# A change to a kernel

A Trainium2 kernel in Tile for eight cores. Each change is traced through the code before it is run; then its result is given, and at the end why.

## The inputs

From the reference program:

~~~python
D_MODEL = 2048
BATCH = 1
SEQ = 256
DEPTH = 2
GRID_W = 64
CTX_LEN = 256
N_MLA_HEADS = 8
Q_RANK = 512
KV_RANK = 256
QK_NOPE = 128
QK_ROPE = 64
V_HEAD = 128
QK_HEAD = QK_NOPE + QK_ROPE
ATTN_SCALE = QK_HEAD ** -0.5
MLA_IN = Q_RANK + KV_RANK + QK_ROPE
MLA_OUT = N_MLA_HEADS * V_HEAD
Q_BLOCK = 128
ROPE_AXIS = QK_ROPE // 2
ROPE_FREQS = ROPE_AXIS // 2
ROPE_THETA = 10000.0
POOL_WIDTH = D_MODEL // 2
POOL_WINDOWS = (2, 4, 8, 16)
POOL_GROUPS = len(POOL_WINDOWS)
POOL_GROUP = POOL_WIDTH // POOL_GROUPS
IN_WIDTH = MLA_IN + POOL_WIDTH
EVEN_MIX_WIDTH = MLA_OUT + POOL_WIDTH
FOURIER_GROUPS = 4
FOURIER_GROUP = D_MODEL // FOURIER_GROUPS
D_FF = 4 * D_MODEL
EPS = 1e-6
N_EVEN = (DEPTH + 1) // 2
N_ODD = DEPTH // 2
kernel_name = 'hybrid_mla_pool_fourier_dit'
_drawn_inputs = setup_float32
def setup_float32(seed: int = 0) -> dict:
    key = jax.random.key(0)
    ks = jax.random.split(key, 20)
    def nrm(k, shape, scale):
        return jax.random.normal(k, shape, jnp.float32) * scale
    return {
        'x': nrm(ks[0], (BATCH, SEQ, D_MODEL), 1.0),
        'c': nrm(ks[1], (BATCH, D_MODEL), 1.0),
        'ctx': nrm(ks[2], (BATCH, CTX_LEN, D_MODEL), 1.0),
        'c_ctx': nrm(ks[3], (D_MODEL,), 1.0),
        'w_mod': nrm(ks[4], (DEPTH, D_MODEL, 6 * D_MODEL), 0.5 * D_MODEL ** -0.5),
        'b_mod': nrm(ks[5], (DEPTH, 6 * D_MODEL), 0.02),
        'norm1': 1.0 + nrm(ks[6], (DEPTH, D_MODEL), 0.05),
        'norm2': 1.0 + nrm(ks[7], (DEPTH, D_MODEL), 0.05),
        'w_in': nrm(ks[8], (N_EVEN, D_MODEL, IN_WIDTH), D_MODEL ** -0.5),
        'q_norm': 1.0 + nrm(ks[9], (N_EVEN, Q_RANK), 0.05),
        'w_uq': nrm(ks[10], (N_EVEN, Q_RANK, N_MLA_HEADS * QK_HEAD), Q_RANK ** -0.5),
        'kv_norm': 1.0 + nrm(ks[11], (N_EVEN, KV_RANK), 0.05),
        'w_ukv': nrm(ks[12], (N_EVEN, KV_RANK, N_MLA_HEADS * (QK_NOPE + V_HEAD)), KV_RANK ** -0.5),
        'w_pool': nrm(ks[13], (N_EVEN, POOL_GROUPS, POOL_GROUP, POOL_GROUP), POOL_GROUP ** -0.5),
        'pool_scale': 1.0 + nrm(ks[14], (N_EVEN, POOL_WIDTH), 0.1),
        'w_out_even': nrm(ks[15], (N_EVEN, EVEN_MIX_WIDTH, D_MODEL), EVEN_MIX_WIDTH ** -0.5),
        'w_out_odd': nrm(ks[16], (N_ODD, D_MODEL, D_MODEL), D_MODEL ** -0.5),
        'w_mlp1': nrm(ks[17], (DEPTH, D_MODEL, D_FF), D_MODEL ** -0.5),
        'w_mlp2': nrm(ks[18], (DEPTH, D_FF, D_MODEL), D_FF ** -0.5),
        'final_norm': 1.0 + nrm(ks[19], (D_MODEL,), 0.05),
    }
def setup_float32(seed=0):
    import zlib
    import numpy as np
    out = dict(_drawn_inputs(seed))
    spreads = {}
    factors = {'ctx': 5.174,
     'norm1': 3.855,
     'q_norm': 8.0,
     'w_uq': 2.997,
     'kv_norm': 8.0,
     'pool_scale': 2.755,
     'norm2': 4.68}
    for name, (base, spread) in spreads.items():
        noise = np.random.default_rng([zlib.crc32(name.encode()), seed]).standard_normal(out[name].shape)
        drawn = base * np.exp(spread * noise) if base else spread * noise
        out[name] = __import__('jax').numpy.asarray(drawn.astype(out[name].dtype))
    for name, factor in factors.items():
        out[name] = (out[name] * factor).astype(out[name].dtype)
    return out
def setup_inputs():
    return {k: jnp.asarray(v).astype(jnp.bfloat16) for k, v in setup_float32(0).items()}
~~~

## The kernel

This version passes the check below. Lines that stand in the diff are not repeated here, as marked.

~~~python
import numpy as np
import concourse.bass as bass
import concourse.tile as tile
from concourse import mybir
BF = mybir.dt.bfloat16
F16 = mybir.dt.float16
U16 = mybir.dt.uint16
F32 = mybir.dt.float32
A = mybir.AluOpType
AF = mybir.ActivationFunctionType
AX = mybir.AxisListType
ALL8 = ("core_a", "core_b", "hbm")
GROUPS = [list(range(8))]
EPS = 1e-6
SCALE = 192.0 ** -0.5
def input_shard_spec():
    return {
        "w_mlp1": (None, None, ALL8),
        "w_mlp2": (None, None, ALL8),
        "w_out_even": (None, None, ALL8),
        "w_out_odd": (None, None, ALL8),
        "w_uq": (None, None, ALL8),
        "w_ukv": (None, None, ALL8),
        "w_pool": (None, ("core_a", "core_b"), None, "hbm"),
        "pool_scale": (None, ALL8),
        "norm1": (None, ALL8),
        "norm2": (None, ALL8),
        "final_norm": (ALL8,),
    }
def _tables():
    n = np.arange(256)
    row, col = n // 64, n % 64
    inv = 10000.0 ** (-2.0 * np.arange(16) / 32)
    ang = np.stack([row[:, None] * inv, col[:, None] * inv], 1)
    ang = np.broadcast_to(ang[:, :, None, :], (256, 2, 2, 16)).reshape(256, 64)
    cosT, sinT = np.cos(ang).T, np.sin(ang).T
    cs_q = np.concatenate([cosT, sinT], 0)
    cs_k = np.concatenate([cosT, sinT], 1)
    ab = np.zeros((64, 256))
    for m in range(64):
        ab[m, m] = ab[m, 64 + m] = 1.0
        a, h, f = m // 32, (m // 16) % 2, m % 16
        if h == 0:
            src, s = a * 32 + 16 + f, -1.0
        else:
            src, s = a * 32 + f, 1.0
        ab[src, 128 + m] = ab[src, 192 + m] = s
    mt = np.zeros((8, 256, 256))
    for r in range(8):
        w = (2, 4, 8, 16)[r // 2]
        for t in range(256):
            lo, hi = max(0, t - w // 2), min(256, t + w // 2)
            mt[r, lo:hi, t] += 1.0 / (hi - lo)
# ... lines 54 to 60 stand in the diff
def kernel(tc, ins, outs):
    nc = tc.nc
    out = outs[0]
    mm, act, vec = nc.tensor.matmul, nc.scalar.activation, nc.vector
    cs_q, cs_k, ab, mt, dft, dfs = _tables()
    f16 = lambda v, nm: nc.inline_tensor(np.ascontiguousarray(v).astype(np.float16), name=nm)
    d_csq, d_csk, d_ab = f16(cs_q, "t_csq"), f16(cs_k, "t_csk"), f16(ab, "t_ab")
    d_mt, d_dft, d_dfs = f16(mt, "t_mt"), f16(dft, "t_dft"), f16(dfs, "t_dfs")
    d_id16 = f16(np.eye(128), "t_id16")
    d_id32 = nc.inline_tensor(np.eye(128, dtype=np.float32), name="t_id32")
    pid = nc.sync.partition_id()
    ld = nc.sync.dma_start
    lds = nc.scalar.dma_start
    def gather(dst, src, pat="R p c -> S p R c"):
        with tc.collective(replica_groups=GROUPS, shared_outs=[dst], sems=1) as cc:
            (r,) = cc.sems
# ... lines 77 to 82 stand in the diff
    ):
        P_mm = lambda shape=(128, 512), dt=F32: psp.tile(list(shape), dt, name="mm", tag="mm", bufs=4)
        P_acc = lambda shape=(128, 512), dt=F32: psp.tile(list(shape), dt, name="acc", tag="acc", bufs=2)
        P_tp = lambda shape=(128, 512), dt=F32: psp.tile(list(shape), dt, name="tp", tag="tp", bufs=2)
        id32 = pp.tile([128, 128], F32, name="id32")
        id16 = pp.tile([128, 128], F16, name="id16")
        idb = pp.tile([128, 128], BF, name="idb")
        ones32 = pp.tile([128, 128], F32, name="ones32")
        ones16 = pp.tile([128, 128], F16, name="ones16")
        onesb = pp.tile([128, 8], BF, name="onesb")
        epst = pp.tile([128, 1], F32, name="epst")
        vec.memset(ones32[:], 1.0)
        vec.memset(ones16[:], 1.0)
        vec.memset(onesb[:], 1.0)
        vec.memset(epst[:], EPS)
        CC = pp.tile([128, 2, 16], BF, name="CC")
        lds(out=CC[:, 0, :], in_=ins["c"][0, :].rearrange("(p k) -> p k", p=128))
        lds(out=CC[:, 1, :], in_=ins["c_ctx"][:].rearrange("(p k) -> p k", p=128))
        lds(out=id16[:], in_=d_id16[:, :])
        lds(out=id32[:], in_=d_id32[:, :])
        vec.tensor_copy(idb[:], id32[:])
        SC = pp.tile([128, 16, 2], F16, name="SC")
        for s in range(2):
            act(SC[:, :, s], CC[:, s, :], AF.Silu)
        VR = pp.tile([128, 128], BF, name="VR")
        vec.memset(VR[:], 0.0)
        V = pp.tile([128, 48], F32, name="V")
# ... lines 110 to 119 stand in the diff
            for b in range(2):
                ld(out=VR[l * 12 + b * 6:l * 12 + b * 6 + 6, :],
                   in_=bsrc[:, bass.ds(pid, 1), b, :].rearrange("j r p -> j (r p)"))
        lds(out=VR[24:28, :], in_=ins["norm1"].rearrange("l (b p) -> (l b) p", b=2))
        lds(out=VR[28:32, :], in_=ins["norm2"].rearrange("l (b p) -> (l b) p", b=2))
        lds(out=VR[32:34, :], in_=ins["final_norm"].rearrange("(b p) -> b p", b=2))
        lds(out=VR[34:35, :], in_=ins["pool_scale"][:, :])
        lds(out=VR[35:39, :], in_=ins["q_norm"].rearrange("o (b p) -> (o b) p", b=4))
        lds(out=VR[39:41, :], in_=ins["kv_norm"].rearrange("o (b p) -> (o b) p", b=2))
        vps = P_tp((128, 128), BF)
        nc.tensor.transpose(vps[:], VR[:], idb[:])
        vec.tensor_copy(V[:], vps[:, 0:48])
# ... lines 132 to 159 stand in the diff
            ld(out=WL[:, q * 8:q * 8 + 8, :], in_=wi[:, q * 8:q * 8 + 8, bass.ds(pid * 128, 128)])
        WP = s1.tile([128, 16, 256], BF, name="WP")
        for q in range(4):
            ld(out=WP[:, q * 4:q * 4 + 4, :], in_=wi[:, q * 4:q * 4 + 4, bass.ds((pid // 2) * 256 + 832, 256)])
        WUQ = s1.tile([128, 4, 192], BF, name="WUQ")
        ld(out=WUQ[:], in_=ins["w_uq"][0].rearrange("(c p) n -> p c n", p=128))
        WUK = s1.tile([128, 2, 256], BF, name="WUK")
        ld(out=WUK[:], in_=ins["w_ukv"][0].rearrange("(c p) n -> p c n", p=128))
        WPO = s1.tile([128, 2, 128], BF, name="WPO")
        ld(out=WPO[:], in_=ins["w_pool"][0, 0].rearrange("(c p) n -> p c n", p=128))
        MT = s1.tile([128, 2, 256], F16, name="MT")
        ld(out=MT[:], in_=d_mt[bass.ds(pid, 1), :, :].rearrange("r (c p) t -> p (r c) t", p=128))
        CSQ = s1.tile([128, 256], F16, name="CSQ")
        ld(out=CSQ[:], in_=d_csq[:, :])
        CSK = s1.tile([64, 512], F16, name="CSK")
        ld(out=CSK[:], in_=d_csk[:, :])
        AB = s1.tile([64, 256], F16, name="AB")
        ld(out=AB[:], in_=d_ab[:, :])
        XO = s1.tile([128, 2, 256], BF, name="XO")
        ld(out=XO[:], in_=ins["x"][0].rearrange("(t p) n -> p t n", p=128)[:, :, bass.ds(pid * 256, 256)])
# ... lines 180 to 194 stand in the diff
                    kk = hh * 8 + k
                    nc.tensor.transpose(tp[:, k, :], xn[:, kk * 128:(kk + 1) * 128], id16[:])
                dst = HT[:, hh * 8:hh * 8 + 8, i * 128:(i + 1) * 128]
                if hh == 0:
                    vec.tensor_copy(dst, tp[:])
                else:
                    nc.scalar.copy(dst, tp[:])
        x0T = pp.tile([128, 2, 256], F32, name="x0T")
        tpo = P_tp((128, 2, 256), BF)
        for b in range(2):
            for t in range(2):
                nc.tensor.transpose(tpo[:, b, t * 128:(t + 1) * 128], XO[:, t, b * 128:(b + 1) * 128], idb[:])
        vec.tensor_copy(x0T[:], tpo[:])
        psL = P_acc()
        for k in range(16):
            R, b = k // 2, k % 2
            for s in range(2):
                hsl = HT[:, k, s * 256:(s + 1) * 256]
                a_, sh_ = R1[:, R, s * 4 + b:s * 4 + b + 1], R1[:, R, s * 4 + 2 + b:s * 4 + 3 + b]
                if k % 4 == 3:
                    act(hsl, hsl, AF.Identity, scale=a_, bias=sh_)
                else:
                    vec.tensor_scalar(hsl, hsl, a_, sh_, A.mult, A.add)
            mm(psL[:], lhsT=WL[:, k, :], rhs=HT[:, k, :], start=k == 0, stop=k == 15)
# ... lines 219 to 226 stand in the diff
            wv = WQ[:, c, 128:192].rearrange("p (a h f) -> p a h f", a=2, h=2)
            wr = WQ[:, c, 192:256].rearrange("p (a h f) -> p a h f", a=2, h=2)
            vec.tensor_scalar(wr[:, :, 0, :], wv[:, :, 1, :], -1.0, None, A.mult)
            vec.tensor_copy(wr[:, :, 1, :], wv[:, :, 0, :])
        WK = s1.tile([128, 2, 256], F16, name="WK")
        for c in range(2):
            vec.tensor_scalar(WK[:, c, :], WUK[:, c, :], V[:, 39 + c:40 + c], None, A.mult)
        pl = s1.tile([128, 2, 256], F16, name="pl")
        for t in range(2):
            ps = P_mm((128, 256))
            for k in range(16):
                mm(ps[:], lhsT=HT[:, k, t * 128:(t + 1) * 128], rhs=WP[:, k, :], start=k == 0, stop=k == 15)
            vec.tensor_copy(pl[:, t, :], ps[:])
        pld = s1.tile([128, 2, 256], F16, name="pld")
        for b in range(2):
            ps = P_mm((128, 256))
            for t in range(2):
                mm(ps[:], lhsT=pl[:, t, b * 128:(b + 1) * 128], rhs=MT[:, t, :], start=t == 0, stop=t == 1)
            vec.tensor_copy(pld[:, b, :], ps[:])
        pyS = s1.tile([128, 256], F16, name="pyS")
        ps = P_mm((128, 256))
# ... lines 248 to 255 stand in the diff
        nrm = P_tp((128, 6))
        for kb in range(4):
            for c in range(2):
                mm(nrm[:, kb:kb + 1], lhsT=sqk[:, c, kb * 128:(kb + 1) * 128], rhs=onesb[:, 0:1], start=c == 0, stop=c == 1)
        for qb in range(2):
            for c in range(4):
                mm(nrm[:, 4 + qb:5 + qb], lhsT=sqL[:, c, qb * 128:(qb + 1) * 128], rhs=onesb[:, 0:1], start=c == 0, stop=c == 3)
        rr = s1.tile([128, 6], F32, name="rr")
        act(rr[:, 0:4], nrm[:, 0:4], AF.Sqrt, scale=1.0 / 256, bias=epst[:])
        act(rr[:, 4:6], nrm[:, 4:6], AF.Sqrt, scale=1.0 / 512, bias=epst[:])
        vec.reciprocal(rr[:], rr[:])
        qsc = s1.tile([128, 2], F32, name="qsc")
        vec.tensor_scalar(qsc[:], rr[:, 4:6], SCALE, None, A.mult)
        dg = s1.tile([128, 4, 128], F16, name="dg")
        rkb = P_mm()
        for kb in range(4):
            vec.tensor_scalar(dg[:, kb, :], id16[:], rr[:, kb:kb + 1], None, A.mult)
            mm(rkb[:, kb * 128:(kb + 1) * 128], lhsT=ones16[:], rhs=dg[:, kb, :], start=True, stop=True)
        rkS = s1.tile([128, 512], F32, name="rkS")
        nc.scalar.copy(rkS[:], rkb[:])
        t12 = s1.tile([64, 2, 256], F16, name="t12")
        for h in range(2):
            vec.tensor_tensor(t12[:, h, :], latR[0:64, 6, 0:256], CSK[:, h * 256:(h + 1) * 256], A.mult)
        psk = P_mm()
        mm(psk[:, 0:256], lhsT=AB[:, 0:128], rhs=t12[:, 0, :], start=True, stop=False)
        mm(psk[:, 0:256], lhsT=AB[:, 128:256], rhs=t12[:, 1, :], start=False, stop=True)
        mm(psk[:, 256:512], lhsT=AB[:, 0:128], rhs=latR[0:64, 6, 256:512], start=True, stop=True)
        krD = s1.tile([128, 512], F16, name="krD")
        nc.scalar.copy(krD[:], psk[:])
        qnT = s1.tile([128, 2, 256], F16, name="qnT")
        for h in range(2):
            ps = P_mm((128, 256))
            for c in range(4):
                mm(ps[:], lhsT=WQ[:, c, h * 128:(h + 1) * 128], rhs=latR[:, c, 0:256], start=c == 0, stop=c == 3)
            if h == 0:
                vec.tensor_copy(qnT[:, 0, :], ps[:])
            else:
                vec.tensor_tensor(qnT[:, 1, :], ps[:], CSQ[:], A.mult)
        ps = P_mm()
        for c in range(2):
            mm(ps[:], lhsT=WK[:, c, 0:128], rhs=latR[:, 4 + c, :], start=c == 0, stop=c == 1)
        knT = s1.tile([128, 512], F16, name="knT")
        vec.tensor_tensor(knT[:], ps[:], rkS[:], A.mult)
        psv = P_mm((128, 4, 128))
        for kb in range(4):
            for c in range(2):
                mm(psv[:, kb, :], lhsT=latR[:, 4 + c, kb * 128:(kb + 1) * 128], rhs=WK[:, c, 128:256], start=c == 0, stop=c == 1)
        VV = s1.tile([128, 4, 128], F16, name="VV")
        for kb in range(4):
            act(VV[:, kb, :], psv[:, kb, :], AF.Copy, scale=rr[:, kb:kb + 1])
        PT = s1.tile([128, 4, 256], F16, name="PT")
        for qb in range(2):
            pss = P_mm()
            mm(pss[:], lhsT=qnT[:, 0, qb * 128:(qb + 1) * 128], rhs=knT[:], start=True, stop=False)
            mm(pss[:], lhsT=qnT[:, 1, qb * 128:(qb + 1) * 128], rhs=krD[:], start=False, stop=True)
            mx = s1.tile([128, 1], F32, name="mx", tag="mx", bufs=2)
            vec.reduce_max(mx[:], pss[:], axis=AX.X)
            nb = s1.tile([128, 1], F32, name="nb", tag="nb", bufs=2)
            vec.tensor_scalar(nb[:], mx[:], qsc[:, qb:qb + 1], -1.0, A.mult, A.mult)
            pr = s1.tile([128, 512], F16, name="pr", tag="pr", bufs=2)
            sm = s1.tile([128, 1], F32, name="sm", tag="sm", bufs=2)
            act(pr[:], pss[:], AF.Exp, scale=qsc[:, qb:qb + 1], bias=nb[:], accum_out=sm[:])
            vec.reciprocal(sm[:], sm[:])
            vec.tensor_scalar(pr[:], pr[:], sm[:], None, A.mult)
            tp = P_tp((128, 4, 128), F16)
            for kb in range(4):
                nc.tensor.transpose(tp[:, kb, :], pr[:, kb * 128:(kb + 1) * 128], id16[:])
            vec.tensor_copy(PT[:, :, qb * 128:(qb + 1) * 128], tp[:])
        pso = P_mm((128, 256))
        for kb in range(4):
# ... lines 326 to 343 stand in the diff
            for k in range(8):
                mm(ps[:], lhsT=WO[:, 8 + k, b * 128:(b + 1) * 128], rhs=pyR[:, k, :], start=k == 0, stop=False)
            for k in range(8):
                mm(ps[:], lhsT=WO[:, k, b * 128:(b + 1) * 128], rhs=atR[:, k, :], start=False, stop=k == 7)
            vec.scalar_tensor_tensor(x1T[:, b, :], ps[:], MD0[:, 0, b:b + 1], x0T[:, b, :], A.mult, A.add)
# ... lines 349 to 371 stand in the diff
            return st, r
        def bcast(v, nm, rows=None):
            d = s2.tile([128, 2, 128], F32, name="bd", tag="bd", bufs=2)
            ps = P_tp((128, 2, 128))
            for t in range(2):
                vec.tensor_scalar(d[:, t, :], id32[:], v[:, t:t + 1], None, A.mult)
                mm(ps[:, t, :], lhsT=ones32[:], rhs=d[:, t, :], start=True, stop=True)
# ... lines 379 to 513 stand in the diff
        fnb = bcast(V[:, 32:34], "fnb")
        x3R = pp.tile([128, 2, 256], F32, name="x3R")
        tp = P_tp((128, 2, 256))
        for t in range(2):
            for b in range(2):
                nc.tensor.transpose(tp[:, t, b * 128:(b + 1) * 128], x3T[:, b, t * 128:(t + 1) * 128], id32[:])
        nc.scalar.copy(x3R[:], tp[:])
        psY = [P_acc((128, 256)) for _ in range(2)]
        for p in range(4):
            for R in range(8):
                for jj in range(2):
                    for t in range(2):
# ... lines 526 to 532 stand in the diff
        for t in range(2):
            vec.scalar_tensor_tensor(x4[:, t, :], psY[t][:], r3sq[:, t:t + 1], g2b[:], A.mult, A.mult)
# ... lines 535 to 546 stand in the diff
        s2cm.__exit__(None, None, None)
~~~

## The check

Each version is built for the chip and then run in the instruction-level simulator with its race detector on. The run must end, and the outputs must be finite and agree with the reference within bounds. A version can fail by a data race, a semaphore race, a deadlock, NaN or inf, wrong values, a read of memory that it has not written, or a refusal by the build. The simulator fills memory that was never written with NaN and refuses most reads of bytes that still belong to an earlier tile. Tile gives a tile its slot at its first write; tiles of one tag take their slots in the order in which the code first writes them, while other ready work may be reordered; a deadlock over slots is found when the kernel is built. The race detector takes semaphore waits and drains, with what follows from them, as order. Queue order serves between TensorE's matmuls and transposes, except in the row-tile case below; on another engine it does not order a compute instruction's write after an earlier compute instruction's read, whatever the distance. It also counts as data races, when nothing orders them, two engines on one PSUM bank and 32-partition quadrant, reads included; two matmuls from different row tiles of one tiling mode into one bank and quadrant; and two Pool instructions in which different Q7 cores both read or both write the same 16 partitions, the cores being counted from each operand's start partition. A wait on an engine's compute instruction covers its earlier compute instructions. Most reads of SBUF or PSUM bytes last written under another tensor's name are refused, padding included.

## Change 1, to the kernel above

~~~diff
--- before.py
+++ after.py
@@ -54,7 +54,8 @@
             mt[r, t, t] -= 1.0
     k = np.arange(512)
     th = 2 * np.pi * (np.outer(k, k) % 512) / 512
-    dft = np.stack([np.cos(th), np.sin(th)], 0) / np.sqrt(512.0)
+    dft = np.stack([np.cos(th), np.sin(th)], 1) / np.sqrt(512.0)
+    dft = dft.reshape(512, 2, 2, 256).transpose(2, 0, 1, 3).reshape(2, 512, 512)
     tn = 2 * np.pi * (np.outer(n, n) % 256) / 256
     dfs = np.stack([np.cos(tn), -np.sin(tn)], 0) / 16.0
     return cs_q, cs_k, ab, mt, dft, dfs
@@ -77,6 +78,7 @@
             inc = cc.remote_dma_broadcast_einops(dst, src, remote_sem=r, repeat=pat)
             cc.wait_inc(r, inc, acquire=[dst])
     with (
+        tc.manual_schedule(engines={mybir.EngineType.SP}),
         tc.sbuf_pool(name="wp", bufs=1) as wp,
         tc.sbuf_pool(name="pp", bufs=1) as pp,
         tc.psum_pool(name="ps", bufs=1) as psp,
@@ -110,10 +112,12 @@
         s1cm = tc.sbuf_pool(name="s1", bufs=1)
         s1 = s1cm.__enter__()
         X = []
+        XB = s1.tile([128, 4, 2048], BF, name="XB", tag="XB")
         for i in range(4):
-            xt = s1.tile([128, 2048], BF, name=f"X{i}", tag=f"X{i}")
+            xt = XB[:, i, :]
             src = ins["x"][0] if i < 2 else ins["ctx"][0]
-            lds(out=xt[:], in_=src[(i % 2) * 128:(i % 2 + 1) * 128, :])
+            for h in range(2):
+                ld(out=xt[:, h * 1024:(h + 1) * 1024], in_=src[(i % 2) * 128:(i % 2 + 1) * 128, h * 1024:(h + 1) * 1024])
             X.append(xt)
         for l in range(2):
             bsrc = ins["b_mod"][l].rearrange("(j r b p) -> j r b p", j=6, r=8, b=2)
@@ -132,28 +136,39 @@
         bias_of = lambda l, j: V[:, l * 12 + j:l * 12 + j + 7:6]
         bias_all = lambda l: V[:, l * 12:l * 12 + 12].rearrange("p (b j) -> p j b", b=2)
         wm = [ins["w_mod"][l].rearrange("(p k) (j r n) -> p k j r n", p=128, j=6, r=8) for l in range(2)]
-        def mod_gemv(l, js, ns):
-            ps = P_tp((128, len(js), 2, ns))
-            for ji, j in enumerate(js):
+        def mod_load(l, js):
+            ws = []
+            for j in js:
                 for kq in range(4):
-                    w = wp.tile([128, 4, 256], BF, name="wm", tag="wm", bufs=8)
+                    w = wp.tile([128, 4, 256], BF, name="wm", tag="wm", bufs=16)
                     ld(out=w[:], in_=wm[l][:, kq * 4:kq * 4 + 4, j, bass.ds(pid, 1), :].rearrange("p k r n -> p k (r n)"))
-                    for k in range(4):
-                        for b in range(2):
-                            kk = kq * 4 + k
-                            mm(ps[:, ji, b, :], lhsT=w[:, k, b * 128:(b + 1) * 128], rhs=SC[:, kk, 0:ns],
-                               start=(ji == 0 and kk == 0 and b == 0), stop=(kk == 15), skip_group_check=True)
+                    ws.append(w)
+            return ws
+        def mod_mm(ws, n, ns):
+            ps = P_tp((128, n, 2, ns))
+            for ji in range(n):
+                for kk in range(16):
+                    w = ws[ji * 4 + kk // 4]
+                    for b in range(2):
+                        mm(ps[:, ji, b, :], lhsT=w[:, kk % 4, b * 128:(b + 1) * 128], rhs=SC[:, kk, 0:ns],
+                           start=(ji == 0 and kk == 0 and b == 0), stop=(kk == 15), skip_group_check=True)
             return ps
-        psA = mod_gemv(0, [0, 1], 2)
-        b1 = pp.tile([128, 2], F32, name="b1")
-        vec.tensor_scalar(b1[:], bias_of(0, 1), 1.0, None, A.add)
-        E1 = pp.tile([128, 2, 2, 2], F32, name="E1")
-        for s in range(2):
-            vec.tensor_tensor(E1[:, s, 0, :], psA[:, 1, :, s], b1[:], A.add)
-            vec.tensor_tensor(E1[:, s, 0, :], E1[:, s, 0, :], V[:, 24:26], A.mult)
-            vec.tensor_tensor(E1[:, s, 1, :], psA[:, 0, :, s], bias_of(0, 0), A.add)
-        R1 = pp.tile([128, 8, 8], F32, name="R1")
-        gather(R1[:], E1[:].rearrange("p a b c -> p (a b c)"))
+        def load_mlp(l):
+            w1, w2 = [], []
+            src = ins["w_mlp1"][l].rearrange("(c p) n -> p c n", p=128)
+            for jp in range(4):
+                w = wp.tile([128, 16, 256], BF, name=f"w1_{jp}", tag=f"w1_{jp}")
+                for q in range(8):
+                    ld(out=w[:, q * 2:q * 2 + 2, :], in_=src[:, q * 2:q * 2 + 2, jp * 256:(jp + 1) * 256])
+                w1.append(w)
+            src = ins["w_mlp2"][l].rearrange("(r j q) n -> q r j n", r=8, j=8)
+            for p in range(4):
+                w = wp.tile([128, 8, 2, 256], BF, name=f"w2_{p}", tag=f"w2_{p}")
+                for R in range(8):
+                    ld(out=w[:, R, :, :], in_=src[:, R, 2 * p:2 * p + 2, :])
+                w2.append(w)
+            return w1, w2
+        wA = mod_load(0, [0, 1])
         WL = s1.tile([128, 16, 128], BF, name="WL")
         wi = ins["w_in"][0].rearrange("(c p) n -> p c n", p=128)
         for q in range(2):
@@ -180,15 +195,27 @@
         WO = wp.tile([128, 16, 256], BF, name="WO", tag="WO")
         for q in range(4):
             ld(out=WO[:, q * 4:q * 4 + 4, :], in_=ins["w_out_even"][0].rearrange("(c p) n -> p c n", p=128)[:, q * 4:q * 4 + 4, :])
+        wB = mod_load(0, [2, 3, 4, 5])
+        w1, w2 = load_mlp(0)
+        psA = mod_mm(wA, 2, 2)
+        b1 = pp.tile([128, 2], F32, name="b1")
+        vec.tensor_scalar(b1[:], bias_of(0, 1), 1.0, None, A.add)
+        E1 = pp.tile([128, 2, 2, 2], F32, name="E1")
+        for s in range(2):
+            vec.tensor_tensor(E1[:, s, 0, :], psA[:, 1, :, s], b1[:], A.add)
+            vec.tensor_tensor(E1[:, s, 0, :], E1[:, s, 0, :], V[:, 24:26], A.mult)
+            vec.tensor_tensor(E1[:, s, 1, :], psA[:, 0, :, s], bias_of(0, 0), A.add)
+        R1 = pp.tile([128, 8, 8], F32, name="R1")
+        gather(R1[:], E1[:].rearrange("p a b c -> p (a b c)"))
         HT = s1.tile([128, 16, 512], F16, name="HT")
         for i in range(4):
             ss = s1.tile([128, 1], F32, name="ss", tag="ss", bufs=2)
             xn = s1.tile([128, 2048], F16, name="xn", tag="xn", bufs=2)
-            act(xn[:], X[i][:], AF.Square, accum_out=ss[:])
+            act(xn[:], X[i], AF.Square, accum_out=ss[:])
             rs = s1.tile([128, 1], F32, name="rs", tag="rs", bufs=2)
             act(rs[:], ss[:], AF.Sqrt, scale=1.0 / 2048, bias=epst[:])
             vec.reciprocal(rs[:], rs[:])
-            vec.tensor_scalar(xn[:], X[i][:], rs[:], None, A.mult)
+            vec.tensor_scalar(xn[:], X[i], rs[:], None, A.mult)
             for hh in range(2):
                 tp = P_mm((128, 8, 128), F16)
                 for k in range(8):
@@ -219,8 +246,9 @@
         latS = s1.tile([128, 512], F16, name="latS")
         vec.tensor_copy(latS[:, 0:256], psL[:, 0:256])
         nc.scalar.copy(latS[:, 256:512], psL[:, 256:512])
-        latR = s1.tile([128, 8, 512], F16, name="latR")
-        gather(latR[:], latS[:])
+        RB = s1.tile([128, 8192], F16, name="RB", tag="XB")
+        latR = RB[:, 0:4096].rearrange("p (r c) -> p r c", r=8)
+        gather(latR, latS[:])
         WQ = s1.tile([128, 4, 256], F16, name="WQ")
         for c in range(4):
             vec.tensor_scalar(WQ[:, c, 0:192], WUQ[:, c, :], V[:, 35 + c:36 + c], None, A.mult)
@@ -248,8 +276,8 @@
         for b in range(2):
             mm(ps[:], lhsT=WPO[:, b, :], rhs=pld[:, b, :], start=b == 0, stop=b == 1)
         vec.tensor_scalar(pyS[:], ps[:], V[:, 34:35], None, A.mult)
-        pyR = s1.tile([128, 8, 256], F16, name="pyR", tag="X0")
-        sqL = s1.tile([128, 8, 256], BF, name="sqL", tag="X2")
+        pyR = RB[:, 4096:6144].rearrange("p (r c) -> p r c", r=8)
+        sqL = s1.tile([128, 8, 256], BF, name="sqL", tag="xn", bufs=2)
         sqk = sqL[:, 4:8, :].rearrange("p (c h) t -> p c (h t)", c=2)
         vec.tensor_tensor(sqk, latR[:, 4:6, :], latR[:, 4:6, :], A.mult)
         act(sqL[:, 0:4, :], latR[:, 0:4, 0:256], AF.Square)
@@ -326,18 +354,14 @@
             mm(pso[:], lhsT=VV[:, kb, :], rhs=PT[:, kb, :], start=kb == 0, stop=kb == 3)
         atS = s1.tile([128, 256], F16, name="atS")
         vec.tensor_copy(atS[:], pso[:])
-        gather(pyR[:], pyS[:])
-        atR = s1.tile([128, 8, 256], F16, name="atR", tag="X1")
-        gather(atR[:], atS[:])
+        gather(pyR, pyS[:])
+        atR = RB[:, 6144:8192].rearrange("p (r c) -> p r c", r=8)
+        gather(atR, atS[:])
         MD0 = pp.tile([128, 4, 2], F32, name="MD0")
-        psB = mod_gemv(0, [2, 3, 4, 5], 1)
+        psB = mod_mm(wB, 4, 1)
         vec.tensor_tensor(MD0[:], psB[:, :, :, 0], bias_all(0)[:, 2:6, :], A.add)
         a2_0 = pp.tile([128, 2], F32, name="a2_0")
         vec.scalar_tensor_tensor(a2_0[:], MD0[:, 2, :], 1.0, V[:, 28:30], A.add, A.mult)
-        R2 = pp.tile([128, 8, 2], F32, name="R2")
-        gather(R2[:], MD0[:, 1, :])
-        sh2_0 = pp.tile([128, 16], BF, name="sh2_0")
-        vec.tensor_copy(sh2_0[:], R2[:].rearrange("p r b -> p (r b)"))
         x1T = pp.tile([128, 2, 256], F32, name="x1T")
         for b in range(2):
             ps = P_acc((128, 256))
@@ -349,23 +373,27 @@
         s1cm.__exit__(None, None, None)
         s2cm = tc.sbuf_pool(name="s2", bufs=1)
         s2 = s2cm.__enter__()
-        def send_x(xT, a):
-            S = s2.tile([128, 516], BF, name="S", tag="S", bufs=2)
-            for b in range(2):
-                act(S[:, b * 256:(b + 1) * 256], xT[:, b, :], AF.Copy, scale=a[:, b:b + 1])
+        def send_x(xT, a, sh, shs=1.0):
+            S = s2.tile([128, 520], BF, name="S", tag="S", bufs=2)
+            Sv = S[:, 0:516].rearrange("p (b c) -> p b c", b=2)
+            vec.memset(Sv[:, :, 257:258], 0.0)
+            vec.tensor_scalar(Sv[:, :, 256], sh, shs, None, A.mult)
+            act(Sv[:, 0, 0:256], xT[:, 0, :], AF.Copy, scale=a[:, 0:1])
+            vec.tensor_scalar(Sv[:, 1, 0:256], xT[:, 1, :], a[:, 1:2], None, A.mult)
             sq = s2.tile([128, 2, 256], BF, name="sq", tag="sq", bufs=2)
-            vec.tensor_tensor(sq[:], xT[:], xT[:], A.mult)
+            act(sq[:, 0, :], xT[:, 0, :], AF.Square)
+            vec.tensor_tensor(sq[:, 1, :], xT[:, 1, :], xT[:, 1, :], A.mult)
             ps = P_tp((128, 2))
             for t in range(2):
                 for b in range(2):
                     mm(ps[:, t:t + 1], lhsT=sq[:, b, t * 128:(t + 1) * 128], rhs=onesb[:, 0:1], start=b == 0, stop=b == 1)
-            vec.tensor_copy(S[:, 512:516].bitcast(F32), ps[:])
-            XR = s2.tile([128, 8, 516], BF, name="XR", tag="XR", bufs=2)
+            vec.tensor_copy(S[:, 516:520].bitcast(F32), ps[:])
+            XR = s2.tile([128, 8, 520], BF, name="XR", tag="XR", bufs=2)
             gather(XR[:].bitcast(U16), S[:].bitcast(U16))
             return XR
         def norm_of(XR, nm):
             st = pp.tile([128, 2], F32, name="st" + nm)
-            vec.tensor_reduce(st[:], XR[:, :, 512:516].bitcast(F32).rearrange("p r t -> p t r"), axis=AX.X, op=A.add)
+            vec.tensor_reduce(st[:], XR[:, :, 516:520].bitcast(F32).rearrange("p r t -> p t r"), axis=AX.X, op=A.add)
             act(st[:], st[:], AF.Sqrt, scale=1.0 / 2048, bias=epst[:])
             r = pp.tile([128, 2], F32, name="r" + nm)
             vec.reciprocal(r[:], st[:])
@@ -379,135 +407,110 @@
             o = pp.tile([128, 256], F32, name=nm)
             nc.scalar.copy(o[:], ps[:].rearrange("p t c -> p (t c)"))
             return o
-        def load_mlp(l):
-            w1, w2 = [], []
-            src = ins["w_mlp1"][l].rearrange("(c p) n -> p c n", p=128)
-            for jp in range(4):
-                w = wp.tile([128, 16, 256], BF, name=f"w1_{jp}", tag=f"w1_{jp}")
-                for q in range(4):
-                    ld(out=w[:, q * 4:q * 4 + 4, :], in_=src[:, q * 4:q * 4 + 4, jp * 256:(jp + 1) * 256])
-                w1.append(w)
-            src = ins["w_mlp2"][l].rearrange("(r j q) n -> q r j n", r=8, j=8)
-            for p in range(4):
-                w = wp.tile([128, 8, 2, 256], BF, name=f"w2_{p}", tag=f"w2_{p}")
-                for R in range(8):
-                    ld(out=w[:, R, :, :], in_=src[:, R, 2 * p:2 * p + 2, :])
-                w2.append(w)
-            return w1, w2
-        def bias_gemv(w1, sh, nm):
-            ps = P_tp((128, 8))
-            for j in range(8):
-                for k in range(16):
-                    mm(ps[:, j:j + 1], lhsT=w1[j // 2][:, k, (j % 2) * 128:(j % 2) * 128 + 128], rhs=sh[:, k:k + 1],
-                       start=k == 0, stop=k == 15)
-            o = pp.tile([128, 8], F32, name=nm)
-            vec.tensor_copy(o[:], ps[:])
-            return o
-        def mlp1(XR, w1, bb, invr):
+        def mlp1(XR, w1, invr):
             AR = []
             for p in range(4):
                 aS = s2.tile([128, 2, 256], BF, name="aS", tag="aS", bufs=2)
                 for jj in range(2):
                     j = 2 * p + jj
-                    ps = P_mm((128, 256))
+                    ps = P_mm((128, 257))
                     for k in range(16):
+                        c = (k % 2) * 258
                         mm(ps[:], lhsT=w1[p][:, k, jj * 128:(jj + 1) * 128],
-                           rhs=XR[:, k // 2, (k % 2) * 256:(k % 2) * 256 + 256], start=k == 0, stop=k == 15)
+                           rhs=XR[:, k // 2, c:c + 257], start=k == 0, stop=k == 15)
                     t = s2.tile([128, 256], F32, name="tz", tag="tz", bufs=2)
-                    vec.scalar_tensor_tensor(t[:], invr[:], bb[:, j:j + 1], ps[:], A.mult, A.add)
+                    vec.scalar_tensor_tensor(t[:], invr[:], ps[:, 256:257], ps[:, 0:256], A.mult, A.add)
                     vec.scalar_tensor_tensor(aS[:, jj, :], t[:], 0.0, t[:], A.max, A.mult)
                 ar = s2.tile([128, 8, 512], BF, name=f"AR{p}", tag=f"AR{p}")
                 gather(ar[:], aS[:].rearrange("p a t -> p (a t)"))
                 AR.append(ar)
             return AR
-        w1, w2 = load_mlp(0)
-        XR1 = send_x(x1T, a2_0)
-        bb0 = bias_gemv(w1, sh2_0, "bb0")
+        XR1 = send_x(x1T, a2_0, MD0[:, 1, :])
+        wC = mod_load(1, [1, 0, 2, 3])
         st1, r1 = norm_of(XR1, "1")
         invr1 = bcast(st1, "invr1")
-        AR = mlp1(XR1, w1, bb0, invr1)
+        AR = mlp1(XR1, w1, invr1)
         r1sq = pp.tile([128, 2], F32, name="r1sq")
         vec.tensor_tensor(r1sq[:], r1[:], r1[:], A.mult)
         r1b = bcast(r1sq, "r1b")
         MD1 = pp.tile([128, 6, 2], F32, name="MD1")
-        psC = mod_gemv(1, [1, 0, 2, 4, 3, 5], 1)
-        for ji, j in enumerate([1, 0, 2, 4, 3, 5]):
-            vec.tensor_tensor(MD1[:, j, :], psC[:, ji, :, 0], bias_of(1, j), A.add)
         a1_1 = pp.tile([128, 2], F32, name="a1_1")
-        vec.scalar_tensor_tensor(a1_1[:], MD1[:, 1, :], 1.0, V[:, 26:28], A.add, A.mult)
         a2_1 = pp.tile([128, 2], F32, name="a2_1")
-        vec.scalar_tensor_tensor(a2_1[:], MD1[:, 4, :], 1.0, V[:, 30:32], A.add, A.mult)
-        E3 = pp.tile([128, 2, 2], F32, name="E3")
-        vec.tensor_copy(E3[:, 0, :], MD1[:, 0, :])
-        vec.tensor_copy(E3[:, 1, :], MD1[:, 3, :])
+        def mod1(ws, js):
+            ps = mod_mm(ws, len(js), 1)
+            for ji, j in enumerate(js):
+                vec.tensor_tensor(MD1[:, j, :], ps[:, ji, :, 0], bias_of(1, j), A.add)
         psY = [P_acc((128, 256)) for _ in range(2)]
-        for p in range(4):
+        def mlp2(p):
             for R in range(8):
                 for jj in range(2):
                     for b in range(2):
                         mm(psY[b][:], lhsT=w2[p][:, R, jj, b * 128:(b + 1) * 128], rhs=AR[p][:, R, jj * 256:(jj + 1) * 256],
                            start=(p == 0 and R == 0 and jj == 0), stop=(p == 3 and R == 7 and jj == 1))
+        for p in range(3):
+            mlp2(p)
+        mod1(wC[0:8], [1, 0])
+        vec.scalar_tensor_tensor(a1_1[:], MD1[:, 1, :], 1.0, V[:, 26:28], A.add, A.mult)
+        mlp2(3)
         x2T = pp.tile([128, 2, 256], F32, name="x2T")
         for b in range(2):
             vec.scalar_tensor_tensor(x2T[:, b, :], psY[b][:], MD0[:, 3, b:b + 1], r1b[:], A.mult, A.mult)
             vec.tensor_tensor(x2T[:, b, :], x2T[:, b, :], x1T[:, b, :], A.add)
-        R3 = pp.tile([128, 8, 4], F32, name="R3")
-        gather(R3[:], E3[:].rearrange("p a b -> p (a b)"))
-        sh1_1 = pp.tile([128, 16], BF, name="sh1_1")
-        sh2_1 = pp.tile([128, 16], BF, name="sh2_1")
-        vec.tensor_copy(sh1_1[:].rearrange("p (r b) -> p r b", b=2), R3[:, :, 0:2])
-        vec.tensor_copy(sh2_1[:].rearrange("p (r b) -> p r b", b=2), R3[:, :, 2:4])
-        XR2 = send_x(x2T, a1_1)
-        WOO = wp.tile([128, 16, 256], BF, name="WOO", tag="WO")
-        for q in range(4):
-            ld(out=WOO[:, q * 4:q * 4 + 4, :], in_=ins["w_out_odd"][0].rearrange("(c p) n -> p c n", p=128)[:, q * 4:q * 4 + 4, :])
-        DF = wp.tile([128, 2, 4, 512], F16, name="DF")
-        for s in range(2):
-            ld(out=DF[:, s, :, :], in_=d_dft[s].rearrange("(c p) k -> p c k", p=128))
+        XR2 = send_x(x2T, a1_1, MD1[:, 0, :], 16.0)
+        wD = mod_load(1, [4, 5])
+        DF = wp.tile([128, 4, 512], F16, name="DF")
+        for q in range(2):
+            ld(out=DF[:, 2 * q:2 * q + 2, :], in_=d_dft[bass.ds(pid % 2, 1), q * 256:(q + 1) * 256, :].rearrange("r (c p) k -> p (r c) k", p=128))
         DS = wp.tile([128, 2, 2, 256], F16, name="DS")
         for s in range(2):
             ld(out=DS[:, s, :, :], in_=d_dfs[s].rearrange("(c p) k -> p c k", p=128))
+        WOO = wp.tile([128, 16, 256], BF, name="WOO", tag="WO")
+        for q in range(8):
+            ld(out=WOO[:, q * 2:q * 2 + 2, :], in_=ins["w_out_odd"][0].rearrange("(c p) n -> p c n", p=128)[:, q * 2:q * 2 + 2, :])
         w1b, w2b = load_mlp(1)
-        G = s2.tile([128, 16, 2, 256], F16, name="G")
-        for g in range(4):
-            for kb in range(4):
-                ps = P_mm((128, 2, 256))
-                for s in range(2):
-                    for d in range(4):
-                        mm(ps[:, s, :], lhsT=DF[:, s, d, kb * 128:(kb + 1) * 128], rhs=WOO[:, g * 4 + d, :], start=d == 0, stop=d == 3)
-                if kb % 2 == 0:
-                    nc.scalar.copy(G[:, g * 4 + kb, :, :], ps[:])
-                else:
-                    vec.tensor_copy(G[:, g * 4 + kb, :, :], ps[:])
-        c0 = P_tp((128, 2))
-        for b in range(2):
-            for k in range(16):
-                mm(c0[:, b:b + 1], lhsT=G[:, k, 0, b * 128:(b + 1) * 128], rhs=sh1_1[:, k:k + 1], start=k == 0, stop=k == 15)
-        c0s = pp.tile([128, 2], F32, name="c0s")
-        vec.scalar_tensor_tensor(c0s[:], c0[:], 16.0, MD1[:, 2, :], A.mult, A.mult)
-        vec.tensor_tensor(x2T[:, :, 0], x2T[:, :, 0], c0s[:], A.add)
+        mod1(wC[8:16], [2, 3])
+        XG = s2.tile([128, 2, 520], BF, name="XG")
+        vpid = nc.vector.partition_id()
+        vec.tensor_copy(XG[:, :, 0:516], XR2[:, bass.ds((vpid // 2) * 2, 2), 0:516])
         st2, r2 = norm_of(XR2, "2")
         pf = s2.tile([128, 2, 512], F16, name="pf")
         for t in range(2):
             ps = P_mm()
-            for k in range(16):
-                c = (k % 2) * 256 + t * 128
-                mm(ps[:], lhsT=XR2[:, k // 2, c:c + 128], rhs=G[:, k, :, :].rearrange("p s n -> p (s n)"), start=k == 0, stop=k == 15)
+            for k in range(4):
+                c = (k % 2) * 258 + t * 128
+                mm(ps[:], lhsT=XG[:, k // 2, c:c + 128], rhs=DF[:, k, :], start=k == 0, stop=k == 3)
             act(pf[:, t, 0:256], ps[:, 0:256], AF.Copy, scale=r2[:, t:t + 1])
             vec.tensor_scalar(pf[:, t, 256:512], ps[:, 256:512], r2[:, t:t + 1], None, A.mult)
-        x3T = pp.tile([128, 2, 256], F32, name="x3T")
-        for b in range(2):
-            ps = P_acc((128, 256))
+        fS = s2.tile([128, 2, 256], F16, name="fS")
+        for b in range(2):
+            ps = P_mm((128, 256))
             for t in range(2):
                 for s in range(2):
                     mm(ps[:], lhsT=pf[:, t, s * 256 + b * 128:s * 256 + b * 128 + 128], rhs=DS[:, s, t, :],
-                       start=(t == 0 and s == 0), stop=(t == 1 and s == 1))
+                       start=(t == 0 and s == 0), stop=(t == 1 and s == 1), skip_group_check=True)
+                    if t == 0 and s == 0:
+                        for k in range(4):
+                            c = (k % 2) * 258 + 256
+                            mm(ps[:, 0:1], lhsT=DF[:, k, b * 128:(b + 1) * 128], rhs=XG[:, k // 2, c:c + 1], start=False, stop=False, skip_group_check=True)
+            if b == 0:
+                vec.tensor_copy(fS[:, b, :], ps[:])
+            else:
+                nc.scalar.copy(fS[:, b, :], ps[:])
+        fR = s2.tile([128, 8, 512], F16, name="fR", tag="AR0")
+        gather(fR[:], fS[:].rearrange("p b t -> p (b t)"))
+        mod1(wD, [4, 5])
+        vec.scalar_tensor_tensor(a2_1[:], MD1[:, 4, :], 1.0, V[:, 30:32], A.add, A.mult)
+        x3T = pp.tile([128, 2, 256], F32, name="x3T")
+        for b in range(2):
+            ps = P_acc((128, 256))
+            for k in range(16):
+                mm(ps[:], lhsT=WOO[:, k, b * 128:(b + 1) * 128], rhs=fR[:, k // 2, (k % 2) * 256:(k % 2) * 256 + 256],
+                   start=k == 0, stop=k == 15)
             vec.scalar_tensor_tensor(x3T[:, b, :], ps[:], MD1[:, 2, b:b + 1], x2T[:, b, :], A.mult, A.add)
-        XR3 = send_x(x3T, a2_1)
-        bb1 = bias_gemv(w1b, sh2_1, "bb1")
+        XR3 = send_x(x3T, a2_1, MD1[:, 3, :])
         st3, r3 = norm_of(XR3, "3")
         invr3 = bcast(st3, "invr3")
-        AR = mlp1(XR3, w1b, bb1, invr3)
+        AR = mlp1(XR3, w1b, invr3)
         r3sq = pp.tile([128, 2], F32, name="r3sq")
         vec.tensor_tensor(r3sq[:], r3[:], r3[:], A.mult)
         g2b = bcast(MD1[:, 5, :], "g2b")
@@ -526,7 +529,8 @@
                         c = jj * 256 + t * 128
                         mm(psY[t][:], lhsT=AR[p][:, R, c:c + 128], rhs=w2b[p][:, R, jj, :],
                            start=(p == 0 and R == 0 and jj == 0), stop=(p == 3 and R == 7 and jj == 1))
-        S = s2.tile([128, 516], BF, name="S", tag="S", bufs=2)
+        S = s2.tile([128, 520], BF, name="S", tag="S", bufs=2)
+        vec.memset(S[:, 512:516], 0.0)
         x4 = s2.tile([128, 2, 256], F32, name="x4")
         x4q = s2.tile([128, 2, 256], F32, name="x4q")
         ss4 = s2.tile([128, 2], F32, name="ss4")
@@ -535,12 +539,12 @@
             vec.tensor_tensor(x4[:, t, :], x4[:, t, :], x3R[:, t, :], A.add)
             act(x4q[:, t, :], x4[:, t, :], AF.Square, accum_out=ss4[:, t:t + 1])
             vec.tensor_tensor(S[:, t * 256:(t + 1) * 256], x4[:, t, :], fnb[:], A.mult)
-        vec.tensor_copy(S[:, 512:516].bitcast(F32), ss4[:])
-        FR = s2.tile([128, 8, 516], BF, name="XR", tag="XR", bufs=2)
+        vec.tensor_copy(S[:, 516:520].bitcast(F32), ss4[:])
+        FR = s2.tile([128, 8, 520], BF, name="XR", tag="XR", bufs=2)
         gather(FR[:].bitcast(U16), S[:].bitcast(U16))
         st4, r4 = norm_of(FR, "4")
         for t in range(2):
-            O = s2.tile([128, 8, 256], BF, name=f"O{t}")
+            O = s2.tile([128, 8, 256], BF, name=f"O{t}", tag=f"AR{t}")
             vec.tensor_scalar(O[:, 0:4, :], FR[:, 0:4, t * 256:(t + 1) * 256], r4[:, t:t + 1], None, A.mult)
             act(O[:, 4:8, :], FR[:, 4:8, t * 256:(t + 1) * 256], AF.Copy, scale=r4[:, t:t + 1])
             ld(out=out[0, t * 128:(t + 1) * 128, :], in_=O[:].rearrange("p r n -> p (r n)"))
~~~

### Trace

1. Hunks in order.
 - `_tables`: `dft` becomes (2, 512, 512), split by output half.
 - `manual_schedule` for SP is added.
 - The X tiles become one `XB`, tag "XB", loaded on SP in halves.
 - `mod_gemv` splits into `mod_load` and `mod_mm`, tag "wm" 8→16 slots; `load_mlp` moves up.
 - `wB`, the MLP loads and `E1`/`R1` move behind `WO`.
 - `latR`, `pyR`, `atR` become views of `RB`, tag "XB"; `sqL` takes tag "xn".
 - `R2` and `sh2_0` go; `S`/`XR` widen to 520 with shift columns.
 - `bias_gemv` goes; `mlp1` uses N=257.
 - The layer-1 modulation is split into `mod1` calls.
 - `G`, `R3`, `c0` go; `XG`, `fS`, `fR` arrive.
 - The tail uses 520 columns, and `O` takes tags AR0/AR1.
 Every left-out line lies in a printed hunk.

2. Space, bytes per partition.
 - wp: wm 16×2048=32768, w1 32768, w2 32768, WO 8192, DF 4096, DS 2048: 112640.
 - pp: constants, VR, V and small tiles to `b1`, E1, R1 2752; x0T to x3R five of 2048 = 10240; five `bcast` outputs 5120; the rest 512: 18624.
 - s1: XB 16384, WL 4096, WP 8192, WUQ to XO 7168, subtotal 35840; HT 16384, xn 8192, ss/rs 128, latS 1024 gives 61568; WQ 2048, WK, pl, pld 3072, pyS 512, rr/qsc 64 gives 67264; dg 1024, rkS 2048, t12, krD, qnT, knT, VV 5120, PT 2048 gives 77504; mx, nb, sm 192, pr 2048, atS 512: 80256.
 - Sum 211520. The Trainium skill's SBUF page gives 224 KiB less 16 KiB scratch, about 208 KiB. It fits by about 1,300.
 - s2: XR 16640, AR 32768, S 2112, sq/bd/aS/tz 8192, XG 2080, pf 2048, fS 1024, x4/x4q 4096, ss4 32, under s1's figure.
 PSUM tags stay 4+2+2 = 8 banks; 257 fp32 is 1028 bytes, inside one bank.

3. Does SP in written order deadlock on "wm"? `wA` takes slots 1–8 and `wB` tiles 1–8 take 9–16. `wB` tile 9 waits for `wA` tile 1, freed by `mod_mm(wA, 2, 2)`, written later. That runs on TensorE, which is not in the manual set, and needs `wA` (issued earlier on SP), `SC` from scalar-queue loads, and a "tp" bank; the earlier `vps` needs VR loads, also issued before `wA`. Nothing it needs is behind `wB` on SP. `wC`'s 16 tiles follow `psB` in the code; `wD`'s 8 follow `mod1(wC[0:8], ...)`. The `w1b`/`w2b` loads follow the last readers in `mlp1` and `mlp2(3)`, and WOO follows WO's last matmul. No cycle forms.

4. Do "tp" or "acc" banks jam? Between `mlp2(2)` and `mlp2(3)`, `psY` holds both "acc" banks, but `mod1` draws "tp". The x3T accumulators come after x2T has read `psY`. Closed.

5. `mod_mm` flags: ji=0, kk=0, b=0 has start and clears the bank's bits. The Trainium skill's PSUM page says a write without it overwrites where the bit is clear, so each other column's first matmul overwrites and the next 15 add. `w = ws[ji * 4 + kk // 4]`: ji=0 kk=0 → 0; kk=15 → 3; ji=3 kk=15 → 15 of 16.

6. Can a peer's broadcast into `RB` land on `XB` still being read? `gather(latR, latS[:])` is RB's first write, so RB's slot needs XB's accessors in the HT loop done. The collective names `shared_outs=[dst]`, through which the peers' readiness is tied to the destination. Locally, `latS` depends on all of HT, which comes from all X reads. The views are 0:4096, 4096:6144, 6144:8192: disjoint, each filled by eight blocks under RB's name before reads. `sqL` is 4096 bytes, equal to `xn`; both halves are written before `nrm` reads them. No unordered pair remains.

7. Are all 520 columns of `S` written before the broadcast? `Sv` is [2][258]: 0–255 data, 256 shift, 257 memset, for each b; 516:520 take two fp32 sums at byte 1032, a multiple of 4. In the tail, 0:512 data, 512:516 memset, 516:520 sums. Every byte has a writer.

8. `mlp1`: k=0 reads R=0 columns 0–256; k=7 reads R=3, 258–514; k=15 reads R=7, 258–514. Column 256 of `ps` is W1ᵀ·shift. The `scalar_tensor_tensor` has one SBUF tensor, one PSUM tensor, and `ps[:, 256:257]` as pointer scalar. The skill's PSUM page allows one PSUM tensor input and does not count pointer scalars. The result is std·bias + product, the old formula.

9. Fourier half. `dft` reshaped to [row, s, half, col] and transposed gives plane `pid % 2` with columns s*256+col. Core 5 takes half 1; `XG` takes XR2 blocks (5//2)*2 = 4, 5, its group's 512 features. k=0 reads block 0 column 0; k=3 reads block 1 columns 258+, matching DF rows 384–511. For core 7 the slice is 6:8, inside 8. Highest XG column read is 514, under the 516 copied.

10. Is the shift still right? Formerly 16·cosᵀsh, taken through WOO (by way of `G`), was added at token 0, times the gate. Now `send_x(..., 16.0)` puts 16·sh in column 256, and `DF[:, k, b * 128:(b + 1) * 128]`, the s=0 part, adds it to `ps[:, 0:1]` after the start matmul has set all 256 columns' bits; the other three token matmuls add. No second start intervenes. The gate comes with `MD1[:, 2, b:b + 1]` after WOO. Equal.

11. `fR`: block R, half b holds feature (2R+b)*128+p, and WOO's k row is the same; k=15 reads R=7, 256:512. Channel transform before WOO equals the old product with `G`. fp16/bf16 operand mixing occurred in the removed `ps` and `c0` products too. `fS` values of a few units suit fp16.

12. Tag AR0 passes ar → fR → ar → O. fR waits on `mlp2(0)`, the next ar on the x3T matmuls, O on the last `psY`. Each predecessor is earlier in the code and none needs its successor. MD1 rows: 1, 0 before `send_x(x2T)`; 2, 3 before x3T and XR3; 4, 5 before `a2_1` and `g2b`.

13. Removed gathers `R2` and `R3` had readers only in removed code (`sh2_0`, `sh1_1`, `sh2_1`), so no remaining wait hung on them. The dynamic read `XR2[:, bass.ds((vpid // 2) * 2, 2), 0:516]` uses Vector's own partition id and follows the XR2 acquire.

14. The riskiest new access is the peers' write to `RB` over `XB`, closed by `shared_outs=[dst]` with the slot's release after the `X[i]` reads. The SBUF margin of about 1,300 bytes is narrow but positive. The forecast is a pass, with residual risk in the space total and SP's fixed order.

Verdict before the run: it passes the check (chance of passing: 80 in 100).

### Result

The version passed the check.

## Why change 1 passed

A near version produced NaN or inf:

~~~text
concourse.bass_interp.WorkerFailure: Worker process crashed during simulation: 1 (exit code 1), 2 (exit code 1), 3 (exit code 1), 4 (exit code 1), 5 (exit code 1), 6 (exit code 1), 7 (exit code 1), 8 (exit code 1)
Worker 1 raised bass_rust.NonfiniteError: XR_1407 has 3 nan elements, 0.0022536057692307695%
(The other workers' errors are in this exception's `raised`, and on stderr.)
~~~

From that version to this one:

~~~diff
--- before.py
+++ after.py
@@ -472,5 +472,5 @@
         XG = s2.tile([128, 2, 520], BF, name="XG")
         vpid = nc.vector.partition_id()
-        vec.tensor_copy(XG[:], XR2[:, bass.ds((vpid // 2) * 2, 2), :].bitcast(BF))
+        vec.tensor_copy(XG[:, :, 0:516], XR2[:, bass.ds((vpid // 2) * 2, 2), 0:516])
         st2, r2 = norm_of(XR2, "2")
         pf = s2.tile([128, 2, 512], F16, name="pf")
@@ -488,8 +488,9 @@
                 for s in range(2):
                     mm(ps[:], lhsT=pf[:, t, s * 256 + b * 128:s * 256 + b * 128 + 128], rhs=DS[:, s, t, :],
-                       start=(t == 0 and s == 0), stop=False)
-            for k in range(4):
-                c = (k % 2) * 258 + 256
-                mm(ps[:, 0:1], lhsT=DF[:, k, b * 128:(b + 1) * 128], rhs=XG[:, k // 2, c:c + 1], start=False, stop=k == 3, skip_group_check=True)
+                       start=(t == 0 and s == 0), stop=(t == 1 and s == 1), skip_group_check=True)
+                    if t == 0 and s == 0:
+                        for k in range(4):
+                            c = (k % 2) * 258 + 256
+                            mm(ps[:, 0:1], lhsT=DF[:, k, b * 128:(b + 1) * 128], rhs=XG[:, k // 2, c:c + 1], start=False, stop=False, skip_group_check=True)
             if b == 0:
                 vec.tensor_copy(fS[:, b, :], ps[:])
~~~

The deciding place is the copy into `XG`. `send_x` puts two fp32 sums in `S` with `vec.tensor_copy(S[:, 516:520].bitcast(F32), ps[:])`. Columns 516 to 519 of every `XR2` block therefore hold fp32 halves, and a low half can have any bits, including a bf16 NaN pattern.

Two other uses keep the types straight: the gather moves the block as `U16`, and `norm_of` reads the columns back as `F32`. The near version copied `XR2[:, bass.ds((vpid // 2) * 2, 2), :].bitcast(BF)`, all 520 columns, so those halves were read as bf16 numbers.

Its message fits. Three elements at 0.0022536% means 133120 elements, which is 128 × 2 × 520: exactly that two-block read, not all of `XR` (532480). The message names no column, but this version reads columns 0 to 515 of the same data and passes, so the three lie in columns 516 to 519. A high half is a bf16 NaN only if its fp32 sum is inf or NaN, and `norm_of` reads those sums in the version that passed, so they are low halves. There are 512 low halves, and 254 of 65536 bit patterns are bf16 NaN, so about two were to be expected.

The second hunk only moves the shift matmuls inside the accumulation and changes stop flags and group checks. Those matmuls read `XG`, not `XR2`, so that hunk has no part in this message.

This version copies `0:516` only. The matmuls read `XG` up to column 514 at most, so nothing needed is lost. The rule that a NaN read stops the run comes from the message and the check.

The extra columns feed no matmul, so harm on a chip looks unlikely; not run.

The trace in hindsight. The forecast was right. Steps 7 and 9 together hold the deciding facts: the sums lie at 516:520, and "Highest XG column read is 514, under the 516 copied" (258 + 256 = 514). Neither asked what a bf16 read of the sums would give, and step 14 named the `RB` write as riskiest instead.

Step 2 recounts to 112640 + 18624 + 80256 = 211520, leaving about 1,300. Step 6 rested partly on a guess that `shared_outs=[dst]` ties the peers' readiness to the destination; the printed lines show only the argument. The pass settles the doubts about space, the SP order and the `RB` views as far as the build and simulator go.

To carry over. When a buffer packs fp32 words beside bf16 data, check that every copy or compute read in bf16 stops short of the packed words; raw halves can be NaN patterns and stop the simulator even if nothing uses them.
